# A change to a kernel

A Trainium2 kernel in Tile. Each change is traced through the code before it is run; then its result is given, and at the end why.

## The inputs

From the reference program:

~~~python
D_MODEL = 1024
BATCH = 1
SEQ = 512
DEPTH = 1
CONV_WIDTH = 512
CONV_K = 31
HGRN_HEADS = 4
HGRN_DK = 128
HGRN_DV = 128
HGRN_KW = HGRN_HEADS * HGRN_DK
HGRN_VW = HGRN_HEADS * HGRN_DV
CHUNK = 64
MEM_LEN = 256
XA_HEADS = 4
XA_HEAD_DIM = D_MODEL // XA_HEADS
N_GROUPS = 4
EXPERTS_PER_GROUP = 8
N_EXPERTS = N_GROUPS * EXPERTS_PER_GROUP
TOP_K = 2
D_FF = 512
EPS = 1e-6
ROUTER_BIAS_SCALE = 0.01
_COLS = (CONV_WIDTH, CONV_WIDTH, HGRN_KW, HGRN_KW, HGRN_VW, HGRN_VW, D_MODEL, D_MODEL)
IN_COLS = sum(_COLS)
SPLITS = [sum(_COLS[:i]) for i in range(1, len(_COLS))]
kernel_name = 'hybrid_conv_hgrn2_xattn_hmoe_layer'
_drawn_inputs = setup_inputs
def setup_inputs(seed: int = 0) -> dict:
    key = jax.random.key(seed)
    ks = iter(jax.random.split(key, 32))
    def nrm(shape, fan_in):
        return jax.random.normal(next(ks), shape, jnp.float32) * (fan_in ** -0.5)
    def gain(shape):
        return 1.0 + 0.02 * jax.random.normal(next(ks), shape, jnp.float32)
    def small(shape, scale):
        return scale * jax.random.normal(next(ks), shape, jnp.float32)
    L = DEPTH
    return {
        'x': jax.random.normal(next(ks), (BATCH, SEQ, D_MODEL), jnp.float32),
        'mem': jax.random.normal(next(ks), (BATCH, MEM_LEN, D_MODEL), jnp.float32),
        'norm_mix_g': gain((L, D_MODEL)),
        'w_in': nrm((L, D_MODEL, IN_COLS), D_MODEL),
        'conv_w': nrm((L, CONV_K, CONV_WIDTH), CONV_K),
        'conv_b': small((L, CONV_WIDTH), 0.02),
        'conv_ln_g': gain((L, CONV_WIDTH)),
        'conv_ln_b': small((L, CONV_WIDTH), 0.02),
        'conv_w_out': nrm((L, CONV_WIDTH, D_MODEL), CONV_WIDTH),
        'hgrn_lb_logits': small((L + 1, HGRN_KW), 0.5),
        'hgrn_onorm_g': gain((L, HGRN_DV)),
        'hgrn_w_out': nrm((L, HGRN_VW, D_MODEL), HGRN_VW),
        'w_mix_out': nrm((L, D_MODEL, D_MODEL), D_MODEL),
        'norm_xa_g': gain((L, D_MODEL)),
        'norm_mem_g': gain((L, D_MODEL)),
        'xa_w_q': nrm((L, D_MODEL, D_MODEL), D_MODEL),
        'xa_w_k': nrm((L, D_MODEL, D_MODEL), D_MODEL),
        'xa_w_v': nrm((L, D_MODEL, D_MODEL), D_MODEL),
        'xa_w_o': nrm((L, D_MODEL, D_MODEL), D_MODEL),
        'norm_ffn_g': gain((L, D_MODEL)),
        'router_group_w': nrm((L, D_MODEL, N_GROUPS), D_MODEL),
        'router_group_b': small((L, N_GROUPS), ROUTER_BIAS_SCALE),
        'router_expert_w': nrm((L, D_MODEL, N_EXPERTS), D_MODEL),
        'router_expert_b': small((L, N_EXPERTS), ROUTER_BIAS_SCALE),
        'moe_w_gate': nrm((L, N_EXPERTS, D_MODEL, D_FF), D_MODEL),
        'moe_w_up': nrm((L, N_EXPERTS, D_MODEL, D_FF), D_MODEL),
        'moe_w_down': nrm((L, N_EXPERTS, D_FF, D_MODEL), D_FF),
        'final_norm_g': gain((D_MODEL,)),
    }
def setup_inputs(seed=0):
    import zlib
    import numpy as np
    out = dict(_drawn_inputs(seed))
    spreads = {}
    factors = {'norm_mix_g': 3.029,
     'conv_b': 2.827,
     'conv_ln_g': 12.345,
     'conv_ln_b': 14.28,
     'hgrn_onorm_g': 5.244,
     'norm_xa_g': 8.0,
     'norm_mem_g': 4.897,
     'router_group_b': 44.264,
     'router_expert_b': 38.504,
     'final_norm_g': 9.73,
     'norm_ffn_g': 8.0}
    for name, (base, spread) in spreads.items():
        noise = np.random.default_rng([zlib.crc32(name.encode()), seed]).standard_normal(out[name].shape)
        drawn = base * np.exp(spread * noise) if base else spread * noise
        out[name] = jnp.asarray(drawn.astype(out[name].dtype))
    for name, factor in factors.items():
        out[name] = (out[name] * factor).astype(out[name].dtype)
    return out
~~~

## The kernel

This version passes the check below. Parts that the changes do not touch are left out, as marked.

~~~python
from contextlib import ExitStack
import numpy as np
import concourse.bacc as bacc
import concourse.bass as bass
import concourse.tile as tile
from concourse import bass_utils, mybir
from concourse._compat import with_exitstack
from concourse.bass import ds
F32 = mybir.dt.float32
F32R = mybir.dt.float32r
BF16 = mybir.dt.bfloat16
I32 = mybir.dt.int32
U8 = mybir.dt.uint8
AF = mybir.ActivationFunctionType
OP = mybir.AluOpType
AX = mybir.AxisListType
PSUM = bass.MemoryType.PSUM
SP, ACT, DVE = mybir.EngineType.SP, mybir.EngineType.Activation, mybir.EngineType.DVE
# ... lines 19 to 21 left out
D = 1024
NB = 4
# ... lines 24 to 27 left out
NE = 32
FF = 512
LEVELS = (64, 32, 16, 8, 4, 2, 1)
NST = 4
# ... lines 32 to 53 left out
def pe_cost(out, kw):
    n = free_size(out)
    if kw.get("lhsT") is not None and kw["lhsT"].dtype == F32R:
        return 0.42 * n if n >= 256 else 213
    return 1.68 * n if kw.get("lhsT") is not None else 110
@with_exitstack
def tile_layer(ctx, tc, x, mem, norm_mix_g, w_in, conv_w, conv_b, conv_ln_g, conv_ln_b, conv_w_out,
# ... lines 61 to 67 left out
    V, S, G, PE = meters
# ... lines 69 to 76 left out
    const = ctx.enter_context(tc.tile_pool(name="const", bufs=1))
    keep = ctx.enter_context(tc.tile_pool(name="keep", bufs=1))
    pool = ctx.enter_context(tc.tile_pool(name="pool", bufs=3))
    psum = ctx.enter_context(tc.tile_pool(name="psum", bufs=8, space=PSUM))
    ctx.enter_context(tc.manual_schedule())
    def unit(name, dt=F32):
        return pool.tile([128, 2048], dt, name=name, tag="u", bufs=16)
    def side(name):
        return pool.tile([128, 1024], F32, name=name, tag="x", bufs=2)
    def q4(name, dt=F32, tag="o"):
        return pool.tile([128, 1024], dt, name=name, tag=tag, bufs=4 if tag == "o" else 3)
    def bank(name):
        return psum.tile([128, 512], F32, name=name, tag="b")
    plan = []
    def plan_t(w, c0, ncols, nk):
        for c in range(c0, c0 + ncols, 256):
            for k in range(0, nk, 4):
                plan.append((w, k, 4, c, 256))
    def plan_n(w, c0, ncols):
        for c in range(c0, c0 + ncols, 512):
            for k in range(0, 8, 2):
                plan.append((w, k, 2, c, 512))
    raws, splits, used = [], [], [0]
    RAW, SPL, WIDE = 4, 3, 16
    extra = []
    def push_raw():
        i = len(raws)
        w, k, nk, c, n = plan[i]
        if i < WIDE:
            if i % 2 == 0:
                raws.append(unit("raw2"))
            else:
                raws.append(raws[i - 1])
# ... lines 110 to 115 left out
        raw = pool.tile([128, 1024], F32, name="raw", tag="raw", bufs=2)
        nc.sync.dma_start(out=raw.rearrange("p (k c) -> p k c", k=nk),
                          in_=w[k * 128:(k + nk) * 128, c:c + n].rearrange("(k p) c -> p k c", p=128))
        raws.append(raw)
    def push_split(lo_eng=None):
# ... lines 121 to 124 left out
        hi, lo = q4("wh", F32R, "wh"), q4("wl", F32R, "wl")
        raw = raws[i][:, i % 2 * 1024:][:, :1024] if i < WIDE else raws[i]
        S.copy(out=hi, in_=raw)
        (lo_eng or (V if i < WIDE and i % 2 else G)).tensor_tensor(out=lo, in0=raw, in1=hi.bitcast(F32), op=OP.subtract)
        splits.append(tuple(t.rearrange("p (k c) -> p k c", k=nk) for t in (hi, lo)))
# ... lines 130 to 153 left out
    def step(t):
        try:
            t[1] = next(t[0]) or 0
# ... lines 157 to 160 left out
    def drain(t=None):
        while threads if t is None else t in threads:
            step(t or threads[0])
    def start_thread(gen):
        t = [gen, 0]
        threads.append(t)
# ... lines 167 to 173 left out
        PE.matmul(ps, lhsT=a[0], rhs=b[0], start=start, stop=False)
        PE.matmul(ps, lhsT=a[0], rhs=b[1], start=False, stop=False)
        PE.matmul(ps, lhsT=a[1], rhs=b[0], start=False, stop=stop)
    def gemm_t(ncols, nk, act, n, evac, parts=1, mid=None):
        for c in range(0, ncols, 256):
            pss = [bank("pt") for _ in range(2)]
            ws = []
            for kh in range(nk // 4):
                ws.append(chunk(SPL if parts == 1 else 2))
# ... lines 183 to 205 left out
    def gemm_n(act, blocks, evac, stagger=False, mid=None, after={}):
        pss = [bank("pn") for _ in range(blocks)]
# ... lines 208 to 212 left out
        for j in range(2 if stagger else 4):
            w = chunk()
            for b in range(blocks):
# ... lines 216 to 221 left out
        if stagger:
            ws = [chunk(2), chunk(2)]
            for b in range(blocks):
                for j in range(2):
                    part(2 + j, ws[j], b)
                    if j == 0 and b == blocks - 1:
# ... lines 228 to 231 left out
                if b == blocks - 1:
# ... lines 233 to 248 left out
    xs = keep.tile([128, NB, D], F32, name="xs")
    memx = unit("memx").rearrange("p (b d) -> p b d", b=2)
# ... lines 251 to 254 left out
    for _ in range(2):
        push_raw()
    gmix = q4("gmix")
    extra.append(lambda: nc.sync.dma_start(out=gmix, in_=norm_mix_g.to_broadcast([128, D])))
    for b in range(NB):
        extra.append(lambda b=b: nc.sync.dma_start(out=xs[:, b, :], in_=x[b * 128:(b + 1) * 128, :]))
    extra.append(lambda: done.add("x"))
# ... lines 262 to 268 left out
    tmp = unit("tmp")
# ... lines 270 to 272 left out
    G.memset(tmp[:, 128:384], 0.0)
    ident = const.tile([128, 128], F32, name="ident")
    G.affine_select(ident, ones, pattern=[[1, 128]], compare_op=OP.is_equal, fill=0.0, base=0,
                    channel_multiplier=-1)
    identr = const.tile([128, 128], F32R, name="identr")
    V.tensor_copy(out=identr, in_=ident)
    onesr = const.tile([128, 128], F32R, name="onesr")
    V.tensor_copy(out=onesr, in_=ones)
    st = const.tile([128, 96], F32, name="st")
    def rsqrt_steps(v, y, t):
        V.tensor_scalar(y.bitcast(I32), v.bitcast(I32), 1, None, op0=OP.arith_shift_right)
# ... lines 284 to 286 left out
        for _ in range(3):
# ... lines 288 to 293 left out
    def rsqrt(ssq, y, t, n):
        V.tensor_scalar(ssq, ssq, 1.0 / n, EPS, op0=OP.mult, op1=OP.add)
        for _ in rsqrt_steps(ssq, y, t):
            pass
    def rsqrt_col(v, y, t, p):
        V.tensor_scalar(y.bitcast(I32), v.bitcast(I32), 1, None, op0=OP.arith_shift_right)
# ... lines 300 to 302 left out
        V.scalar_tensor_tensor(t, y, v, y, op0=OP.mult, op1=OP.mult)
# ... lines 304 to 306 left out
        V.tensor_tensor(out=y, in0=y, in1=t, op=OP.mult)
        yield
        V.scalar_tensor_tensor(t, y, v, y, op0=OP.mult, op1=OP.mult)
# ... lines 310 to 312 left out
        V.tensor_scalar(p, p, t, 1.875, op0=OP.mult, op1=OP.add)
        yield
        V.tensor_tensor(out=y, in0=y, in1=p, op=OP.mult)
        yield
    def act_pair(name, dt=F32R):
        hi = [unit(name + "h", dt) for _ in range(2)]
        lo = [unit(name + "l", dt) for _ in range(2)]
# ... lines 320 to 324 left out
        ps = bank("px")
# ... lines 326 to 328 left out
        S.copy(out=dst_h, in_=pv)
        V.tensor_tensor(out=dst_l, in0=pv, in1=dst_h.bitcast(F32), op=OP.subtract)
    memT = [unit("memT", F32R).rearrange("p (k t) -> p k t", k=8) for _ in range(2)]
    gmem = tmp[:, 1152:1160]
    pg = bank("pg")
    PE.transpose(pg[:, :8], grow[:8, :128], ident[:8, :8])
    V.tensor_copy(out=gmem, in_=pg[:, :8])
    sq = [q4("sq") for _ in range(2)]
    for b in range(2):
        S.activation(sq[b], memx[:, b, :], AF.Square, accum_out=st[:, 64 + b:65 + b])
    for k in range(8):
# ... lines 340 to 342 left out
        S.activation(memT[0][:, k, :], pk, AF.Copy, scale=gmem[:, k:k + 1])
# ... lines 344 to 347 left out
    rsqrt(st[:, 64:66], st[:, 66:68], st[:, 68:70], D)
    diag, rmem = (tmp[:, c:c + 256] for c in (1280, 1536))
    for b in range(2):
        V.tensor_scalar(diag[:, b * 128:(b + 1) * 128], ident, st[:, 66 + b:67 + b], None, op0=OP.mult)
# ... lines 352 to 354 left out
    for name, ap, n in (("cb", conv_b[0], 4), ("lng", conv_ln_g[0], 4), ("lnb", conv_ln_b[0], 4),
                        ("lb0", hgrn_lb_logits[0], 4), ("lb1", hgrn_lb_logits[1], 4), ("on", hgrn_onorm_g[0], 1),
                        ("ffn", norm_ffn_g[0], 8)):
        small.append((rows[at:at + n, :], ap.rearrange("(r p) -> r p", p=128)))
        vec_at[name] = at
        at += n
    small.append((trows[:TAPS * 4, :], conv_w.rearrange("t (c p) -> (t c) p", p=128)))
    extra.append(lambda: [nc.sync.dma_start(out=a, in_=b) for a, b in small])
# ... lines 363 to 386 left out
    PCo = const.tile([128, 4, 64], F32, name="PCo")
    tli = const.tile([1, 2 * NTL + 1], I32, name="tli")
    def prepare():
        yield from until("x")
        yield 20000
        for b in range(NB):
            sq = q4("sq")
            S.activation(sq, xs[:, b, :], AF.Square, accum_out=st[:, b:b + 1])
        rsqrt(st[:, 0:4], st[:, 4:8], st[:, 8:12], D)
        yield now() + 2500
        for b in range(NB):
            t = q4("xn")
            V.scalar_tensor_tensor(t, xs[:, b, :], st[:, 4 + b:5 + b], gmix, op0=OP.mult, op1=OP.mult)
            yield now()
            for k2 in range(2):
                sl = slice(b * 128, (b + 1) * 128)
                transposed(t, k2 * 4, hT[0][k2][:, :, sl], hT[1][k2][:, :, sl])
# ... lines 404 to 407 left out
        V.tensor_copy(out=vecs, in_=pv[:, :32])
        V.tensor_scalar(taps, pv[:, 128:128 + TAPS * 4], 0.5, None, op0=OP.mult)
        lbe = tmp[:, 384:400]
        V.tensor_tensor(out=lbe[:, 8:12], in0=vec("lb0", 0, 4), in1=vec("lb1", 0, 4), op=OP.max)
        V.tensor_tensor(out=lbe[:, 0:4], in0=vec("lb0", 0, 4), in1=lbe[:, 8:12], op=OP.subtract)
        V.tensor_tensor(out=lbe[:, 4:8], in0=vec("lb1", 0, 4), in1=lbe[:, 8:12], op=OP.subtract)
        S.activation(lbe[:, 0:8], lbe[:, 0:8], AF.Exp)
        V.tensor_tensor(out=lbe[:, 12:16], in0=lbe[:, 0:4], in1=lbe[:, 4:8], op=OP.add)
# ... lines 416 to 423 left out
        G.iota(prow, pattern=[[1, 128]], base=0, channel_multiplier=0)
        G.iota(pcol, pattern=[[0, 128]], base=0, channel_multiplier=1)
        xr = tmp[:, 768:896].bitcast(I32)
        V.tensor_tensor(out=xr, in0=pcol, in1=prow, op=OP.bitwise_xor)
        V.tensor_tensor(out=trib, in0=prow, in1=pcol, op=OP.is_ge)
        caus, half = tmp[:, 896:1024], tmp[:, 1024:1152]
        V.tensor_tensor(out=caus, in0=prow, in1=pcol, op=OP.is_gt)
        yield
        for li, m in enumerate(LEVELS):
            V.scalar_tensor_tensor(half, xr, float(m), caus, op0=OP.is_ge, op1=OP.mult)
            V.scalar_tensor_tensor(masks[:, li, :], xr, float(2 * m), half, op0=OP.is_lt, op1=OP.mult)
        V.tensor_copy(out=masks[:, 7, :], in_=ident)
        V.memset(reset, 1.0)
        for b in range(NB):
# ... lines 438 to 445 left out
        G.iota(it1, pattern=[[1, 128]], base=1, channel_multiplier=0, allow_small_or_imprecise_dtypes=True)
        G.iota(dn, pattern=[[-1, 4]], base=4, channel_multiplier=0, allow_small_or_imprecise_dtypes=True)
        V.tensor_scalar(dn, dn, BIG, None, op0=OP.mult)
        G.iota(e_row, pattern=[[1, 32]], base=0, channel_multiplier=0, allow_small_or_imprecise_dtypes=True)
        G.iota(e_col, pattern=[[0, 1]], base=0, channel_multiplier=1)
        V.tensor_scalar(base, e_row[:64], -1.0, 32.0, op0=OP.mult, op1=OP.add)
        for e in range(NST):
            V.memset(base[:, e:e + 1], 1e6 * (NST - e))
        V.tensor_scalar(kc[:, 6:7].bitcast(I32), e_col[:64], 31, None, op0=OP.bitwise_and)
        V.tensor_copy(out=kc[:, 0:1], in_=kc[:, 6:7].bitcast(I32))
        V.tensor_scalar(kc[:, 2:3], kc[:, 0:1], -1.0, 32.0, op0=OP.mult, op1=OP.add)
        V.tensor_scalar(kc[:, 3:4], kc[:, 0:1], -1e6, 1e6 * NST, op0=OP.mult, op1=OP.add)
        V.tensor_tensor(out=kc[:, 2:3], in0=kc[:, 2:3], in1=kc[:, 3:4], op=OP.max)
        V.memset(R2, 0.0)
        V.tensor_tensor(out=wr, in0=wr, in1=vec("ffn", 0, 8)[:, :, None].to_broadcast([128, 8, 36]), op=OP.mult)
    keyT = unit("keyT").rearrange("p (k t) -> p k t", k=8)
    valN = unit("valN").rearrange("p (b d) -> p b d", b=2)
    start_thread(prepare())
    first_key = []
    def ev_key(i, ps):
        if i == 0:
            first_key.append(ps)
# ... lines 468 to 473 left out
        V.tensor_tensor(out=keyT[:, i, :], in0=ps, in1=rmem, op=OP.mult)
    def ev_val(b, ps):
        S.activation(valN[:, b, c * 512:(c + 1) * 512], ps, AF.Copy, scale=st[:, 66 + b:67 + b])
# ... lines 477 to 480 left out
    def u4(name, dt=F32):
        return unit(name, dt).rearrange("p (c t) -> p c t", c=4)
    Vn2 = [side("Vn").rearrange("p (b v) -> p b v", b=2) for _ in range(2)]
    Vn = [Vn2[b // 2][:, b % 2, :] for b in range(NB)]
    gemm_n(act_h, NB, lambda b, ps: S.copy(out=Vn[b], in_=ps))
    cum, kT, qT = u4("cum"), u4("kT"), u4("qT")
    def ev_f(i, ps):
        S.activation(cum[:, i, :], ps, AF.Tanh, scale=0.5)
# ... lines 489 to 491 left out
    def ev_silu2(dst, name):
        def ev(i, ps):
            S.activation(dst[:, i, :], ps, AF.Tanh, scale=0.5)
# ... lines 495 to 500 left out
    def hgrn_state():
# ... lines 502 to 504 left out
        ssq, y, t = st[:, 16:32], st[:, 32:48], st[:, 48:64]
        sq = q4("sq")
        for b in range(NB):
            po = bank("po")
            for h in range(NH):
                sl = slice(h * 128, (h + 1) * 128)
                PE.matmul(po[:, sl], lhsT=ST[:, b, sl], rhs=Vn[b][:, sl], start=True, stop=b == 0)
                if b:
                    PE.matmul(po[:, sl], lhsT=qe[:, h, b * 128:(b + 1) * 128], rhs=hs[:, h, :],
                              start=False, stop=True)
            if b < NB - 1:
# ... lines 516 to 522 left out
                for h in range(NH):
                    sl = slice(h * 128, (h + 1) * 128)
                    PE.matmul(pst[:, sl], lhsT=kn[:, sl], rhs=Vn[b][:, sl], start=True, stop=True)
# ... lines 526 to 533 left out
            for h in range(NH):
                S.activation(sq[:, :128], oN[:, b, h * 128:(h + 1) * 128], AF.Square,
                             accum_out=ssq[:, b * 4 + h:b * 4 + h + 1])
            yield now()
        rsqrt(ssq, y, t, 4 * 128)
        V.tensor_scalar(y, y, 0.5, None, op0=OP.mult)
        for b in range(NB):
# ... lines 541 to 546 left out
        for h in range(NH):
            ps = bank("pot")
            for b in range(NB):
                PE.transpose(ps[:, b * 128:(b + 1) * 128], oN[:, b, h * 128:(h + 1) * 128], ident)
            V.scalar_tensor_tensor(gT[:, h, :], ps, vec("on", 0), gT[:, h, :], op0=OP.mult, op1=OP.mult)
            S.activation(ohl[0][:, h, :], gT[:, h, :], AF.Copy, scale=0.5)
# ... lines 553 to 555 left out
    def hgrn_scores():
# ... lines 557 to 563 left out
        G.memset(ST, 0.0)
        def scores(li, left, right, at):
            for b in range(NB):
# ... lines 567 to 584 left out
        for li, m in enumerate(LEVELS):
# ... lines 586 to 592 left out
            if prev is None:
# ... lines 594 to 609 left out
        V.tensor_tensor(out=kevb, in0=cvb[:, :, 127:128].to_broadcast([128, 16, 128]), in1=cvb, op=OP.subtract)
        S.activation(ke, ke, AF.Exp)
        yield from scores(6, prev, prev, at)
        V.tensor_copy(out=elast, in_=qe.rearrange("p c (n t) -> p (c n) t", t=128)[:, :, 127])
        V.tensor_tensor(out=qe, in0=qe, in1=qT, op=OP.mult)
        yield
        V.tensor_tensor(out=ke, in0=ke, in1=kT, op=OP.mult)
# ... lines 617 to 623 left out
        ps = bank(name)
# ... lines 625 to 628 left out
    def conv():
# ... lines 630 to 652 left out
        S.activation(mu, pmu, AF.Copy, scale=1.0 / CW)
        sq = u4("sq")
        for c in range(5):
            if c < 4:
                V.tensor_tensor(out=cv[:, c, :], in0=cv[:, c, :], in1=mu, op=OP.subtract)
                S.activation(sq[:, c, :], cv[:, c, :], AF.Square)
# ... lines 659 to 666 left out
        V.tensor_copy(out=v, in_=pvar)
        yield
        V.tensor_scalar(v, v, 1.0 / CW, EPS, op0=OP.mult, op1=OP.add)
        V.tensor_scalar(y.bitcast(I32), v.bitcast(I32), 1, None, op0=OP.arith_shift_right)
        V.tensor_scalar(y.bitcast(I32), y.bitcast(I32), -1.0, float(0x5F3759DF), op0=OP.mult, op1=OP.add)
        yield
        for _ in range(3):
# ... lines 674 to 690 left out
    for c in range(2):
        def ev_cg(i, ps):
            S.activation(uT[:, 2 * c + i, :], ps, AF.Tanh, scale=0.5)
# ... lines 694 to 704 left out
    def ev_gate(i, ps):
# ... lines 706 to 708 left out
        S.activation(gates[w][i // 4][:, i % 4, :], ps, AF.Tanh, scale=0.5)
# ... lines 710 to 713 left out
        V.scalar_tensor_tensor(t, t, 1.0, ps, op0=OP.add, op1=OP.mult)
# ... lines 715 to 717 left out
    def ev_conv(i, ps):
        t0, t1 = (gates[w][i // 4][:, i % 4, :] for w in range(2))
        V.scalar_tensor_tensor(t0, t0, 1.0, ps, op0=OP.add, op1=OP.mult)
        V.tensor_tensor(out=t0, in0=t0, in1=t1, op=OP.add)
        h, l = (mT[j][i // 4][:, i % 4, :] for j in range(2))
        S.copy(out=h, in_=t0)
        G.tensor_tensor(out=l, in0=t0, in1=h.bitcast(F32), op=OP.subtract)
# ... lines 725 to 727 left out
    h2T = [[unit("h2", F32R).rearrange("p (b k t) -> p b k t", b=4, k=4) for _ in range(2)] for _ in range(2)]
    def resid(b, c, ps, half, col):
        t = xs[:, b, c * 512:(c + 1) * 512]
        V.scalar_tensor_tensor(t, ps, half, t, op0=OP.mult, op1=OP.add)
        sq = q4("sq")
        S.activation(sq[:, :512], t, AF.Square, accum_out=st[:, col + 4 * c + b:col + 4 * c + b + 1])
    xg = [unit("xg").rearrange("p (b d) -> p b d", b=NB) for _ in range(2)]
    def gained(b, c, eng):
        eng.tensor_tensor(out=xg[c][:, b, :], in0=xs[:, b, c * 512:(c + 1) * 512], in1=gxa[:, c * 512:(c + 1) * 512],
# ... lines 737 to 739 left out
    def h2_first():
        for b in range(NB):
            gained(b, 0, G)
        yield now() + 5000
        for b in range(NB):
            h2_piece(b, 0)
            yield now()
    gemm_n(taker(mT), NB, lambda b, ps: resid(b, 0, ps, 0.5, 64))
# ... lines 748 to 754 left out
    def split_kv(h):
        t = unit("kv", F32R).rearrange("p (i two m) -> p i two m", i=4, two=2)
# ... lines 757 to 761 left out
    gemm_n(taker(mT), NB, ev_mix, stagger=True)
    drain()
    dump("x1", xs)
    rq, nrq = st[:, 80:84], st[:, 84:88]
    def rest_of_h2():
        h2_piece(3, 1)
        V.tensor_tensor(out=st[:, 64:68], in0=st[:, 64:68], in1=st[:, 68:72], op=OP.add)
        rsqrt(st[:, 64:68], rq, st[:, 72:76], D)
        V.tensor_scalar(nrq, rq, -1.0 / 16.0, None, op0=OP.mult)
        V.tensor_scalar(rq, rq, 1.0 / 16.0, None, op0=OP.mult)
    mx, sm = st[:, 0:16], st[:, 16:32]
# ... lines 773 to 776 left out
    def scores(h, q2):
        Ps = q4("P").rearrange("p (b m) -> p b m", b=4)
        for b2 in range(2):
# ... lines 780 to 789 left out
            for j in range(2):
                b = b2 * 2 + j
                S.activation(Ps[:, b, :], pv3[:, j, :], AF.Exp, scale=rq[:, b:b + 1],
                             bias=mx[:, a + j:a + j + 1], accum_out=sm[:, a + j:a + j + 1])
        V.reciprocal(sm[:, h * 4:h * 4 + 4], sm[:, h * 4:h * 4 + 4])
        V.tensor_tensor(out=Ps, in0=Ps,
                        in1=sm[:, h * 4:h * 4 + 4, None].to_broadcast([128, 4, 256]), op=OP.mult)
        return Ps
    def probs_t(h, Ps):
        PT[h] = unit("PT", F32R).rearrange("p (i c t) -> p i c t", i=2, c=2)
        for mc in range(2):
            ps = bank("ppt")
            for b in range(NB):
# ... lines 803 to 816 left out
    for h in range(NH):
        q2 = [q4("q2", F32R).rearrange("p (k t) -> p k t", k=2) for _ in range(2)]
# ... lines 819 to 830 left out
        if h > 0:
            pv_out(h - 1)
    eviews = [w.rearrange("e (p k) c -> e p (k c)", k=k) for w, k in ((moe_w_gate, 8), (moe_w_up, 8), (moe_w_down, 4))]
    heavy = [[(NE - 1 - i, 32), (NST + i, 96)] for i in range(HEAVY)]
    mids = [*range(2, NST), *range(NST + HEAVY, NST + HEAVY + MIDS)]
    light = list(range(NST + HEAVY + MIDS, NE - HEAVY))
    triple = [[(mids[i], 64), (light[2 * i], 32), (light[2 * i + 1], 32)] for i in range(len(light) // 2)]
# ... lines 838 to 844 stand in the diff
        res, s0 = [], 0
        for j, (o, cap) in enumerate(blocks[p]):
            off = 0
            while off < cap:
                n = 32 if s0 % 64 or cap - off < 64 else 64
                res.append((s0, n, j, off))
                s0, off = s0 + n, off + n
        return res
    def slots(p):
        return sum(cap for o, cap in blocks[p])
    eidx = [None] * NE
    loaded = {}
    def load_unit(src, i, name):
        u = unit(name)
# ... lines 859 to 862 left out
    def load_halves(src, i, name):
        ts = []
        for h in range(2):
            tag = HALVES[nload[0]][h]
            ts.append(pool.tile([128, 1024], F32, name=name, tag=tag, bufs={"o": 4, "x": 2, "raw": 2}.get(tag, 3)))
# ... lines 868 to 872 left out
            u, kk, n = u[kk // (n // 2)], kk % (n // 2), n // 2
        return u.rearrange("p (k c) -> p k c", k=n)[:, kk, :]
    def expert_src(which, o):
        e = o if o < NST else eidx[o]
        v = eviews[which]
        return v[e] if isinstance(e, int) else v[ds(e, 1)].rearrange("e p c -> p (e c)")
    def loader():
# ... lines 880 to 906 stand in the diff
    plT, pl = bank("plT"), bank("pl")
    rtmp = q4("rtmp")
    rat = [0]
    def rt(*shape):
        n = int(np.prod(shape))
        a = rtmp[:, rat[0]:rat[0] + n]
        rat[0] += n
# ... lines 914 to 919 left out
    def x2_t(b, half):
        ps = bank("px")
        for k in range(4):
            PE.transpose(ps[:, k * 128:(k + 1) * 128], xs[:, b, (half * 4 + k) * 128:(half * 4 + k + 1) * 128], ident)
        return ps
    def half0():
        for b in range(NB):
            ps = x2_t(b, 0)
            V.tensor_copy(out=hb0[:, :, b * 128:(b + 1) * 128], in_=ps.rearrange("p (k t) -> p k t", k=4))
            yield now()
        for k in range(4):
            PE.matmul(plT[:36, :], lhsT=wr[:, k, :], rhs=hb0[:, k, :], start=k == 0, stop=False, skip_group_check=True)
    def turned(b):
        ps = x2_t(b, 1)
        hb1[b] = q4("hb1")
        S.copy(out=hb1[b][:, 0:512], in_=ps)
    def logits(b):
        sl = slice(b * 128, (b + 1) * 128)
        for k in range(4):
            PE.matmul(plT[:36, sl], lhsT=wr[:, 4 + k, :], rhs=hb1[b][:, k * 128:(k + 1) * 128], start=False,
                      stop=k == 3, skip_group_check=True)
        S.copy(out=hb1[b][:36, 512:640], in_=plT[:36, sl])
    def logits_back(b):
        PE.transpose(pl[:, b * 36:(b + 1) * 36], hb1[b][:36, 512:640], ident[:36, :36])
    def factor(b):
        v, y, t, p = (st[:, c + b:c + b + 1] for c in (32, 36, 40, 44))
# ... lines 946 to 958 stand in the diff
    top, quota = rt(4, 8), rt(4)
    PC = rt(4, 64)
    def route(b):
        def col(t):
            return t[:, b:b + 1]
        v0, v1 = top[:, b, 0:1], top[:, b, 1:2]
        V.scalar_tensor_tensor(lg[:, b, :], pl[:, b * 36:(b + 1) * 36], st[:, 36 + b:37 + b], br,
                               op0=OP.mult, op1=OP.add)
        yield
        V.tensor_reduce(out=col(gm), in_=gl[:, b], axis=AX.X, op=OP.max)
# ... lines 969 to 971 left out
        V.tensor_reduce(out=col(kg), in_=gsel[:, b], axis=AX.X, op=OP.max)
# ... lines 973 to 977 left out
        V.max(out=top[:, b], in_=em[:, b])
        yield
        V.tensor_scalar(eq[:, b], em[:, b], v1, None, op0=OP.is_equal)
        V.tensor_scalar(col(quota), v1, v0, 1.0, op0=OP.is_equal, op1=OP.add)
# ... lines 982 to 988 left out
    def go_on(gens, n=99):
        for _ in range(n):
            for g in gens:
                next(g, None)
    def ev_o(b, ps):
        if b == 0:
            V.tensor_scalar(st[:, 32:36], st[:, 32:36], 1.0 / D, EPS, op0=OP.mult, op1=OP.add)
# ... lines 996 to 1002 left out
        if b == 2:
            go_on(ch[0:1], 4)
    def mid_o(b):
        if b == 0:
            drain()
        else:
            turned(b - 1)
# ... lines 1010 to 1018 stand in the diff
            PE.matmul(ppos[:, b * 32:(b + 1) * 32], lhsT=trib if b2 == b else onesb, rhs=Mb[:, b2, :],
                      start=b2 == 0, stop=b2 == b)
        yield
        V.tensor_tensor(out=PC[:, b, 0:32], in0=ppos[:, b * 32:(b + 1) * 32], in1=Mb[:, b], op=OP.mult)
        yield
    OHB = pool.tile([128, 1024], F32, name="OH", tag="raw", bufs=2).rearrange("p (i b s) -> p i b s", i=2, b=4)
    def one_hot(p, pc):
        OH = OHt[p] = OHB[:, p % 2]
        s0 = 0
        for o, n in blocks[p]:
            V.tensor_tensor(out=OH[:, :, s0:s0 + n], in0=it1[:, None, :n].to_broadcast([128, 4, n]),
                            in1=pc[:, :, o:o + 1].to_broadcast([128, 4, n]), op=OP.is_equal)
            s0 += n
        if s0 < 128:
            V.memset(OH[:, :, s0:], 0.0)
    def xt_rows(XT, ps, k):
        V.tensor_tensor(out=XT[:, k:k + 4, :], in0=ps.rearrange("p (k s) -> p k s", k=4),
                        in1=gfn[:, k:k + 4, None].to_broadcast([128, 4, 128]), op=OP.mult)
    def xt_tile():
        return side("XT").rearrange("p (k s) -> p k s", k=8)
    def gather(OH):
        XT = xt_tile()
        for k in range(8):
            if k % 4 == 0:
# ... lines 1043 to 1049 stand in the diff
        return XT
    OHt, XTt = {0: OHB[:, 0]}, {0: xt_tile()}
    g0 = [bank("pd") for _ in range(2)]
    def gather0(b):
        V.tensor_tensor(out=OHt[0][:, b].rearrange("p (j s) -> p j s", j=2),
                        in0=it1[:, None, :64].to_broadcast([128, 2, 64]),
# ... lines 1056 to 1062 stand in the diff
            if k == 3:
                yield
    def chain(b):
        yield from factor(b)
        yield from route(b)
        yield from positions(b)
        yield from gather0(b)
    ch = [chain(b) for b in range(NB)]
    start_thread(half0())
    gemm_n(taker(oT), NB, ev_o, stagger=True, mid=mid_o)
    turned(3)
    logits_back(2)
    go_on(ch[0:3], 2)
    go_on(ch[1:3], 2)
    go_on(ch[0:1], 1)
    go_on(ch[1:2], 1)
    logits(3)
    go_on(ch[2:4], 2)
    go_on(ch[1:4], 2)
# ... lines 1082 to 1098 stand in the diff
            nc.sync.dma_start(out=out[b * 128:(b + 1) * 128, :], in_=xs[:, b, :])
        return
    for b in range(NB):
        PE.matmul(ppos[:, 128:160], lhsT=onesb, rhs=Mb[:, b, :], start=b == 0, stop=b == NB - 1)
    pcnt = bank("pcnt")
    for b in range(NB):
        for j in range(2):
            PE.matmul(pcnt[j * 32:(j + 1) * 32, :1], lhsT=Mb[:, b, :], rhs=onesb[:, :1], start=b == 0, stop=b == NB - 1)
    def order():
# ... lines 1108 to 1111 left out
        V.tensor_scalar(krk, krow, kc[:, 1:2], 0.0, op0=OP.is_gt, op1=OP.add, accum_out=kc[:, 4:5])
        for j in range(2):
            sl = slice(j * 32, (j + 1) * 32)
            V.tensor_scalar(R2[sl, sl], e_row[sl, :], kc[sl, 4:5], None, op0=OP.is_equal)
        V.tensor_copy(out=kc[:, 5:6], in_=pcnt[:64, :1])
    def combine_weights():
        ex, c0 = rt(4), rt(4)
        V.tensor_tensor(out=gex, in0=gl, in1=gm[:, :, None].to_broadcast([128, 4, 4]), op=OP.subtract)
        V.tensor_tensor(out=em, in0=em, in1=top[:, :, 0:1].to_broadcast([128, 4, 32]), op=OP.subtract)
        V.tensor_scalar(em, em, -1000.0, None, op0=OP.max)
        V.tensor_tensor(out=ex, in0=top[:, :, 1], in1=top[:, :, 0], op=OP.subtract)
# ... lines 1123 to 1125 left out
        V.tensor_reduce(out=gs, in_=gex, axis=AX.X, op=OP.add)
        V.scalar_tensor_tensor(c0, ex, 1.0, gs, op0=OP.add, op1=OP.mult)
        V.reciprocal(c0, c0)
        V.tensor_tensor(out=em, in0=em, in1=Mb, op=OP.mult)
        V.tensor_tensor(out=PC[:, :, 32:64], in0=em, in1=c0[:, :, None].to_broadcast([128, 4, 32]), op=OP.mult)
# ... lines 1131 to 1134 left out
        V.tensor_copy(out=ids, in_=pid[0:1, 0:32])
        return pid
    def ordered():
        pct = bank("pct")
        for b in range(NB):
            PE.transpose(pct[:64, b * 128:(b + 1) * 128], PC[:, b, :], ident)
        pcs = q4("pcs")
        S.copy(out=pcs[:64, :512], in_=pct[:64, :])
        ppc = bank("ppc")
        for b in range(NB):
            PE.matmul(ppc[:, b * 64:(b + 1) * 64], lhsT=pcs[:64, b * 128:(b + 1) * 128], rhs=R2, start=True, stop=True)
        V.tensor_copy(out=PCo, in_=ppc[:, :256].rearrange("p (b e) -> p b e", b=4))
    def past_caps(pid):
# ... lines 1148 to 1151 left out
        V.memset(capr[:, NST:NST + HEAVY], 96.0)
        V.memset(capr[:, NST + HEAVY + MIDS:], 32.0)
        V.tensor_tensor(out=crow, in0=pid[0:1, 32:64], in1=capr, op=OP.subtract)
        for i in range(4):
            V.tensor_scalar(nx[:, i, :], crow, float(128 * i), None, op0=OP.is_gt)
        V.tensor_tensor(out=nx[:, 0:2, :], in0=nx[:, 0:2, :], in1=nx[:, 2:4, :], op=OP.add)
        V.tensor_tensor(out=nex, in0=nx[:, 0, :], in1=nx[:, 1, :], op=OP.add)
# ... lines 1159 to 1161 left out
        jt, to, tb, tc_ = (tf[:, i * NTL:(i + 1) * NTL] for i in range(4))
        V.tensor_copy(out=jt, in_=e_row[0:1, :NTL])
        V.tensor_tensor(out=dv, in0=endx[:, None, :].to_broadcast([1, NTL, 32]),
                        in1=jt[:, :, None].to_broadcast([1, NTL, 32]), op=OP.is_le)
        V.tensor_reduce(out=to, in_=dv, axis=AX.X, op=OP.add)
        V.tensor_scalar(to, to, float(NE - 1), None, op0=OP.min)
        V.tensor_tensor(out=dv, in0=dv, in1=nex[:, None, :].to_broadcast([1, NTL, 32]), op=OP.mult)
        V.tensor_reduce(out=tb, in_=dv, axis=AX.X, op=OP.add)
        V.tensor_tensor(out=tb, in0=jt, in1=tb, op=OP.subtract)
        V.tensor_scalar(tb, tb, 128.0, None, op0=OP.mult)
        V.tensor_tensor(out=dv, in0=to[:, :, None].to_broadcast([1, NTL, 32]),
                        in1=e_row[0:1, None, :].to_broadcast([1, NTL, 32]), op=OP.is_equal)
        V.tensor_tensor(out=dv, in0=dv, in1=capr[:, None, :].to_broadcast([1, NTL, 32]), op=OP.mult)
        V.tensor_reduce(out=tc_, in_=dv, axis=AX.X, op=OP.add)
# ... lines 1176 to 1183 stand in the diff
            PE.transpose(ps[:, b * 128:(b + 1) * 128], OH[:, b, :], ident)
# ... lines 1185 to 1205 stand in the diff
        ps = bank("pg")
        for k in range(8):
            for s0, n, j, off in segments(p):
                w = rows_of(ws[j][k // 4], k % 4, 4)
                PE.matmul(ps[s0:s0 + n, :], lhsT=XT[:, k, s0:s0 + n], rhs=w, start=k == 0, stop=k == 7)
            if mid and k == 2:
                mid()
        return ps
    def hidden(sg, hd, n=128):
        ph = bank("ph")
        for k in range(4):
            PE.transpose(ph[:, k * n:(k + 1) * n], sg[:n, k::4], ident[:n, :n])
        S.copy(out=hd[:, :4 * n], in_=ph[:, :4 * n])
    def weighted(pys, wsl, n=128):
        yh, yl = q4("yh", F32R, "wh"), q4("yl", F32R, "wl")
        for hf in range(2):
            sl = slice(hf * 512, (hf + 1) * 512)
            S.activation(yh[:n, sl], pys[hf][:n], AF.Copy, scale=wsl[:n])
            V.scalar_tensor_tensor(yl[:n, sl], pys[hf][:n], wsl[:n], yh[:n, sl].bitcast(F32),
                                   op0=OP.mult, op1=OP.subtract)
        return yh[:n], yl[:n]
    def down(p, hd):
        nw = slots(p)
        ws = loaded[p, 2]
        pys = [bank("py") for _ in range(2)]
        segs = segments(p)
        order = [(k, hf, sg) for k in range(4) for hf in range(2) for sg in segs]
        if p == nblk - 1:
            order = [u for sg in segs for u in order if u[0] < 2 and u[2] == sg] + \
                [u for u in order if u[0] > 1 and u[2] == segs[0]] + [u for u in order if u[0] > 1 and u[2] != segs[0]]
        for k, hf, (s0, n, j, off) in order:
            w = rows_of(ws[j][k // 2], k % 2, 2)[:, hf * 512:(hf + 1) * 512]
            PE.matmul(pys[hf][s0:s0 + n, :], lhsT=hd[:, k * nw + s0:k * nw + s0 + n], rhs=w, start=k == 0, stop=k == 3)
        return weighted(pys, WS[p], nw)
    def combine(oht, y, after=None):
        for b in range(NB):
            for hf in range(2):
                ps = bank("pc")
# ... lines 1244 to 1252 stand in the diff
    def past_block(j):
        oj = nc.values_load(tli[0:1, ds(j, 1)], engines=[SP, DVE], min_val=0, max_val=NE - 1)
        bj = nc.values_load(tli[0:1, ds(j + NTL, 1)], engines=[DVE], min_val=0, max_val=T)
# ... lines 1256 to 1264 stand in the diff
        XT = gather(OH)
# ... lines 1266 to 1274 stand in the diff
            for k in range(8):
                w = ws[which][k // 4].rearrange("p (k c) -> p k c", k=4)[:, k % 4, :]
                PE.matmul(ps, lhsT=XT[:, k, :], rhs=w, start=k == 0, stop=k == 7)
# ... lines 1278 to 1285 stand in the diff
            ps = bank("py")
            for k in range(4):
                w = ws[2][k // 2].rearrange("p (k c) -> p k c", k=2)[:, k % 2, hf * 512:(hf + 1) * 512]
                PE.matmul(ps, lhsT=hd[:, k * 128:(k + 1) * 128], rhs=w, start=k == 0, stop=k == 3)
            pys.append(ps)
        combine(oht, weighted(pys, wsl[:, 0:1]))
    def gain_rows(row):
        gfin = q4("gfin")
        for hf in range(2):
            ps = bank("pgf")
            PE.matmul(ps, lhsT=ident[0:1, 0:1].to_broadcast([1, 128]), rhs=row[:, hf * 512:(hf + 1) * 512],
                      start=True, stop=True)
            S.copy(out=gfin[:, hf * 512:(hf + 1) * 512], in_=ps)
# ... lines 1299 to 1306 stand in the diff
        if p == nblk - 1:
# ... lines 1308 to 1341 stand in the diff
    def norm2(b):
        v, t1, y, t = (st[:, c + b:c + b + 2] for c in (0, 4, 8, 12))
        V.scalar_tensor_tensor(v, t1, 1.0, v, op0=OP.mult, op1=OP.add)
        yield
        V.tensor_scalar(v, v, 1.0 / D, EPS, op0=OP.mult, op1=OP.add)
        yield
        yield from rsqrt_steps(v, y, t)
    fin = [norm2(0), norm2(2)]
# ... lines 1350 to 1356 stand in the diff
            S.activation(rb, rb, AF.Copy, scale=a)
        nc.sync.dma_start(out=out[b * 128:(b + 1) * 128, :], in_=rb)
# ... lines 1359 to 1367 stand in the diff
    go_on(fin[0:1], 5)
    go_on(fin, 12)
    store(0)
    store(1)
    go_on(fin)
    store(2)
    store(3)
# ... lines 1375 to 1378 left out
def kernel(**inputs):
    nc = bacc.Bacc("TRN2", target_bir_lowering=False, num_devices=1)
    arrays, aps = {}, []
    for name in INPUTS:
        a = np.ascontiguousarray(inputs[name])
        arrays[f"in_{name}_dram"] = a
        aps.append(nc.dram_tensor(f"in_{name}_dram", a.shape, mybir.dt.from_np(a.dtype), kind="ExternalInput").ap())
# ... lines 1386 to 1390 left out
~~~

## The check

Each version is built for the chip and then run in the instruction-level simulator with its race detector on. The run must end, and the outputs must be finite and agree with the reference within bounds. A version can fail by a data race, a semaphore race, a deadlock, NaN or inf, wrong values, a read of memory that it has not written, or a refusal by the build. The simulator fills memory that was never written with NaN and refuses most reads of bytes that still belong to an earlier tile. Tile gives a tile its slot at its first write; tiles of one tag take their slots in the order in which the code first writes them, while other ready work may be reordered; a deadlock over slots is found when the kernel is built.

## Change 1, to the kernel above

~~~diff
--- before.py
+++ after.py
@@ -838,7 +838,7 @@
     rest = [(o, 64) for o in mids[len(triple):]]
     rest = [rest[i:i + 2] for i in range(0, len(rest), 2)]
     t, h, r = (iter(v) for v in (triple, heavy, rest[::-1]))
-    blocks = [[(0, 64), (1, 64)]] + [next({"t": t, "h": h, "r": r}[c]) for c in "thtrhtrhtrhrt"]
+    blocks = [[(0, 64), (1, 64)]] + [next({"t": t, "h": h, "r": r}[c]) for c in "tthrhtrhtrhrt"]
     assert sorted(o for blk in blocks for o, cap in blk) == list(range(NE))
     nblk = len(blocks)
     def segments(p):
@@ -880,27 +880,29 @@
         for p, blk in enumerate(blocks):
             for w in range(3):
                 loaded[p, w] = [[] for _ in blk]
-            order = [(w, i, j) for w in range(3) for i in range(2) for j in range(len(blk))]
-            for w, i, j in sorted(order, key=lambda u: p == 1 and blk[u[2]][0] >= NST):
-                o = blk[j][0]
+        for p, blk in enumerate(blocks):
+            order = [(p, w, i, j) for w in range(3) for i in range(2) for j in range(len(blk))]
+            if p == 1:
+                order = order[0::3] + EARLY + order[1::3] + order[2::3]
+            for q, w, i, j in order:
+                if p > 1 and (q, w, i, j) in EARLY:
+                    continue
+                o = blocks[q][j][0]
                 if o >= NST and eidx[o] is None:
                     eidx[o] = nc.values_load(ids[0:1, o:o + 1], engines=[SP], min_val=0, max_val=NE - 1)
                 load = load_halves if nload[0] in HALVES else load_unit
-                loaded[p, w][j].append(load(expert_src(w, o), i, "w" + "gud"[w]))
+                loaded[q, w][j].append(load(expert_src(w, o), i, "w" + "gud"[w]))
                 yield
+    EARLY = [(2, 0, 0, 0), (2, 0, 1, 0)]
     loads, nload, HALVES = loader(), [0], {
-        12: ("wh", "wl"), 15: ("wh", "wl"), 16: ("o", "x"), 17: ("o", "raw")}
+        14: ("wh", "wl"), 17: ("wh", "wl"), 18: ("o", "x"), 19: ("o", "raw")}
     def load_ahead(n):
         while nload[0] < min(n, 6 * NE):
             next(loads)
             nload[0] += 1
-    hn = [unit("hn").rearrange("p (b d) -> p b d", b=2) for _ in range(2)]
     hb0 = unit("hb").rearrange("p (k t) -> p k t", k=4)
-    for t in (*hn, hb0):
-        G.memset(t[:, 0, 0:1], 0.0)
-    def hblk(b):
-        return hn[b // 2][:, b % 2, :]
-    for i in range(2, 10, 2):
+    G.memset(hb0[:, 0, 0:1], 0.0)
+    for i in range(2, 12, 2):
         extra.append(lambda i=i: load_ahead(i))
     gemm_n(taker(oT), NB, lambda b, ps: resid(b, 0, ps, 1.0, 32),
            after={0: lambda: probs_t(3, Ps[3]), 1: lambda: pv_out(3)})
@@ -946,13 +948,6 @@
         V.scalar_tensor_tensor(v, y, 1.0 / D, v, op0=OP.mult, op1=OP.add)
         yield
         yield from rsqrt_col(v, y, t, p)
-    def normed(b, eng):
-        perm = xs[:, b, :].rearrange("p (q k) -> p k q", k=8)
-        h = hblk(b).rearrange("p (k q) -> p k q", k=8)
-        if eng is S:
-            S.activation(h, perm, AF.Copy, scale=st[:, 36 + b:37 + b])
-        else:
-            eng.tensor_scalar(h, perm, st[:, 36 + b:37 + b], None, op0=OP.mult)
     gl, el = lg[:, :, 0:4], lg[:, :, 4:36]
     gm, gs, gsel, gex, kg = rt(4), rt(4), rt(4, 4), rt(4, 4), rt(4)
     em, eq, rank = rt(4, 32), rt(4, 32), rt(4, 32)
@@ -1010,9 +1005,6 @@
         if b > 1:
             logits_back(b - 2)
             go_on(ch[0:1] if b == 2 else ch[1:3], 6)
-        if b == 2:
-            normed(0, S)
-            normed(1, G)
     ppos = bank("ppos")
     def positions(b):
         for b2 in range(b + 1):
@@ -1043,7 +1035,7 @@
                 ps = bank("pd")
             sl = slice(k % 4 * 128, k % 4 * 128 + 128)
             for b in range(NB):
-                PE.matmul(ps[:, sl], lhsT=hblk(b)[:, k * 128:(k + 1) * 128], rhs=OH[:, b, :],
+                PE.matmul(ps[:, sl], lhsT=xs[:, b, k::8], rhs=OH[:, b, :],
                           start=b == 0, stop=b == NB - 1)
             if k % 4 == 3:
                 xt_rows(XT, ps, k - 3)
@@ -1056,7 +1048,7 @@
                         in1=PC[:, b, 0:2, None].to_broadcast([128, 2, 64]), op=OP.is_equal)
         yield
         for k in range(8):
-            PE.matmul(g0[k // 4][:, k % 4 * 128:k % 4 * 128 + 128], lhsT=hblk(b)[:, k * 128:(k + 1) * 128],
+            PE.matmul(g0[k // 4][:, k % 4 * 128:k % 4 * 128 + 128], lhsT=xs[:, b, k::8],
                       rhs=OHt[0][:, b, :], start=b == 0 and k % 4 == 0, stop=b == NB - 1, skip_group_check=True)
             if b == NB - 1 and k % 4 == 3:
                 xt_rows(XTt[0], g0[k // 4], k - 3)
@@ -1082,17 +1074,15 @@
     logits_back(3)
     go_on(ch[0:4], 1)
     go_on(ch[2:4], 4)
-    normed(2, S)
     go_on(ch[2:4], 1)
     go_on(ch[2:3], 1)
     go_on(ch[1:2])
-    normed(3, S)
     go_on(ch[3:4], 3)
     go_on(ch[2:4], 2)
     go_on(ch[2:3], 1)
     go_on(ch[3:4], 6)
     go_on(ch[2:4])
-    load_ahead(18)
+    load_ahead(20)
     dump("x2", xs)
     if upto < 2:
         for b in range(NB):
@@ -1176,8 +1166,11 @@
         V.tensor_tensor(out=tb, in0=tb, in1=tc_, op=OP.add)
         V.tensor_copy(out=tli[:, 0:2 * NTL], in_=tf[:, NTL:3 * NTL])
         V.tensor_copy(out=tli[:, 2 * NTL:], in_=endx[:, NE - 1:NE])
-    acc = xs
-    Y, OHT, WS = {}, {}, {}
+    accs = [unit("acc").rearrange("p (b d) -> p b d", b=2) for _ in range(2)]
+    begun = []
+    Y, OHT, WS, RS = {}, {}, {}, {}
+    def acc(b):
+        return accs[b // 2][:, b % 2, :]
     def turned_oh(OH):
         ps = bank("pst")
         for b in range(NB):
@@ -1185,21 +1178,25 @@
         oht = q4("oht", F32R)[:, :512]
         S.copy(out=oht, in_=ps)
         return oht
-    def sides(p):
+    def slot_cols(p, n):
         OH = OHt[p]
-        OHT[p] = turned_oh(OH)
-        n = len(blocks[p])
         wc = pool.tile([128, 16], F32, name="wc", tag="wc", bufs=2).rearrange("p (b j) -> p b j", b=4)
-        for j, (o, cap) in enumerate(blocks[p]):
+        for j in range(n):
+            o = blocks[p][j][0]
             V.tensor_copy(out=wc[:, :, j:j + 1], in_=PCo[:, :, 32 + o:33 + o])
+        V.tensor_copy(out=wc[:, :, n:n + 1], in_=st[:, 36:40, None])
         pw = bank("pw")
         for s0 in range(0, slots(p), 64):
             for b in range(NB):
-                PE.matmul(pw[s0:s0 + 64, 0:n], lhsT=OH[:, b, s0:s0 + 64], rhs=wc[:, b, 0:n], start=b == 0, stop=b == NB - 1)
+                PE.matmul(pw[s0:s0 + 64, 0:n + 1], lhsT=OH[:, b, s0:s0 + 64], rhs=wc[:, b, 0:n + 1],
+                          start=b == 0, stop=b == NB - 1)
         wsl = pool.tile([128, 8], F32, name="wsl", tag="wsl", bufs=6)
-        for s0, n, j, off in segments(p):
-            V.tensor_copy(out=wsl[s0:s0 + n, 0:1], in_=pw[s0:s0 + n, j:j + 1])
-        WS[p] = wsl[:, 0:1]
+        V.tensor_copy(out=wsl[:slots(p), 1:2], in_=pw[:slots(p), n:n + 1])
+        RS[p] = wsl[:, 1:2]
+        if n:
+            for s0, m, j, off in segments(p):
+                V.tensor_copy(out=wsl[s0:s0 + m, 0:1], in_=pw[s0:s0 + m, j:j + 1])
+            WS[p] = wsl[:, 0:1]
     def proj(p, which, mid=None):
         ws = loaded[p, which]
         XT = XTt[p]
@@ -1244,9 +1241,10 @@
                 sl = slice(hf * 512, (hf + 1) * 512)
                 for i in range(2):
                     PE.matmul(ps, lhsT=oht[:y[i].shape[0], b * 128:(b + 1) * 128], rhs=y[i][:, sl], start=i == 0, stop=i == 1)
-                V.tensor_tensor(out=acc[:, b, sl], in0=ps, in1=acc[:, b, sl], op=OP.add)
+                V.tensor_tensor(out=acc(b)[:, sl], in0=ps, in1=acc(b)[:, sl] if begun else xs[:, b, sl], op=OP.add)
                 if after:
                     after(b, hf)
+        begun.append(1)
     def past(ntile):
         with tc.For_i(0, ntile, 1) as j:
             past_block(j)
@@ -1256,9 +1254,11 @@
         ej = nc.values_load(ids[0:1, ds(oj, 1)], engines=[SP], min_val=0, max_val=NE - 1)
         it6 = q4("it6", tag="wh")
         G.iota(it6[:, :640], pattern=[[1, 640]], base=1, channel_multiplier=0, allow_small_or_imprecise_dtypes=True)
-        pj = pool.tile([128, 8], F32, name="pj", tag="wsl", bufs=6)
+        pj = pool.tile([128, 16], F32, name="pj", tag="wc", bufs=2)
+        pjw = pj[:, 4:12].rearrange("p (b j) -> p b j", j=2)
         V.tensor_copy(out=pj[:, 0:4, None], in_=PCo[:, :, ds(oj, 1)])
-        V.tensor_copy(out=pj[:, 4:8, None], in_=PCo[:, :, ds(oj + 32, 1)])
+        V.tensor_copy(out=pjw[:, :, 0:1], in_=PCo[:, :, ds(oj + 32, 1)])
+        V.tensor_copy(out=pjw[:, :, 1:2], in_=st[:, 36:40, None])
         OH = pool.tile([128, 1024], F32, name="OH", tag="raw", bufs=2)[:, :512].rearrange("p (b s) -> p b s", b=4)
         V.tensor_tensor(out=OH, in0=it6[:, ds(bj, 128)][:, None, :].to_broadcast([128, 4, 128]),
                         in1=pj[:, 0:4, None].to_broadcast([128, 4, 128]), op=OP.is_equal)
@@ -1266,9 +1266,9 @@
         oht = turned_oh(OH)
         pw = bank("pw")
         for b in range(NB):
-            PE.matmul(pw[:, :1], lhsT=OH[:, b, :], rhs=pj[:, 4 + b:5 + b], start=b == 0, stop=b == NB - 1)
+            PE.matmul(pw[:, :2], lhsT=OH[:, b, :], rhs=pjw[:, b, :], start=b == 0, stop=b == NB - 1)
         wsl = pool.tile([128, 8], F32, name="wsl", tag="wsl", bufs=6)
-        V.tensor_copy(out=wsl[:, 0:1], in_=pw[:, :1])
+        V.tensor_copy(out=wsl[:, 0:2], in_=pw[:, :2])
         ws = [[load_unit(v[ds(ej, 1)].rearrange("e p c -> p (e c)"), i, "w") for i in range(2)] for v in eviews]
         def proj1(which):
             ps = bank("pg")
@@ -1278,8 +1278,8 @@
             return ps
         t = q4("sghd")
         sg, hd = t[:, :512], t[:, 512:]
-        S.activation(sg, proj1(0), AF.Silu)
-        V.tensor_tensor(out=sg, in0=proj1(1), in1=sg, op=OP.mult)
+        S.activation(sg, proj1(0), AF.Silu, scale=wsl[:, 1:2])
+        V.scalar_tensor_tensor(sg, proj1(1), wsl[:, 1:2], sg, op0=OP.mult, op1=OP.mult)
         hidden(sg, hd)
         pys = []
         for hf in range(2):
@@ -1299,8 +1299,9 @@
         return gfin
     def known():
         counts.append(ordered_ids())
+        slot_cols(0, 0)
         combine_weights()
-        load_ahead(36)
+        load_ahead(28)
     counts = []
     order()
     for p in range(nblk):
@@ -1308,34 +1309,41 @@
             grow = q4("grow", tag="wl")[0:1, :]
             nc.scalar.dma_start(out=grow, in_=final_norm_g[None, :])
             ntile = nc.values_load(tli[0:1, 2 * NTL:2 * NTL + 1], min_val=0, max_val=NTL)
-        load_ahead(6 * sum(len(blk) for blk in blocks[:p + 1]) + 16 if p else 18)
+        if p > 1:
+            load_ahead(6 * sum(len(blk) for blk in blocks[:p + 1]) + 16)
         if p and p + 1 < nblk:
             one_hot(p + 1, PCo)
         t = q4("sghd")
         sg, hd = t[:, :512], t[:, 512:]
         n = slots(p)
-        S.activation(sg[:n], proj(p, 0, None if p else known)[:n], AF.Silu)
+        pg = proj(p, 0, None if p else known)
+        S.activation(sg[:n], pg[:n], AF.Silu, scale=RS[p][:n])
         if p:
             combine(OHT[p - 1], Y[p - 1])
+        if p == 1:
+            load_ahead(46)
         if p == nblk - 1:
-            sides(p)
+            OHT[p] = turned_oh(OHt[p])
             gfin = gain_rows(grow)
         pu = proj(p, 1)
-        V.tensor_tensor(out=sg[:n], in0=pu[:n], in1=sg[:n], op=OP.mult)
+        V.scalar_tensor_tensor(sg[:n], pu[:n], RS[p][:n], sg[:n], op0=OP.mult, op1=OP.mult)
         if p:
             if p + 1 < nblk:
                 XTt[p + 1] = gather(OHt[p + 1])
+                slot_cols(p + 1, len(blocks[p + 1]))
             hidden(sg, hd, n)
             if p < nblk - 1:
-                sides(p)
+                OHT[p] = turned_oh(OHt[p])
             Y[p] = down(p, hd)
         else:
             ordered()
             hidden(sg, hd, n)
             one_hot(p + 1, PCo)
-            sides(p)
+            OHT[p] = turned_oh(OHt[p])
+            slot_cols(p, len(blocks[p]))
             Y[p] = down(p, hd)
             XTt[p + 1] = gather(OHt[p + 1])
+            slot_cols(p + 1, len(blocks[p + 1]))
             past_caps(counts[0])
     past(ntile)
     res = [unit("res").rearrange("p (b d) -> p b d", b=2) for _ in range(2)]
@@ -1350,7 +1358,7 @@
     def store(b):
         rb, a = res[b // 2][:, b % 2, :], st[:, 8 + b:9 + b]
         if b == 3:
-            V.scalar_tensor_tensor(rb, acc[:, b, :], a, gfin, op0=OP.mult, op1=OP.mult)
+            V.scalar_tensor_tensor(rb, acc(b), a, gfin, op0=OP.mult, op1=OP.mult)
         elif b == 1:
             V.tensor_scalar(rb, rb, a, None, op0=OP.mult)
         else:
@@ -1359,9 +1367,9 @@
     def last(b, hf):
         sl = slice(hf * 512, (hf + 1) * 512)
         t = q4("sq", tag="wl")
-        S.activation(t[:, :512], acc[:, b, sl], AF.Square, accum_out=st[:, 4 * hf + b:4 * hf + b + 1])
+        S.activation(t[:, :512], acc(b)[:, sl], AF.Square, accum_out=st[:, 4 * hf + b:4 * hf + b + 1])
         if b < 3:
-            G.tensor_tensor(out=res[b // 2][:, b % 2, sl], in0=acc[:, b, sl], in1=gfin[:, sl], op=OP.mult)
+            G.tensor_tensor(out=res[b // 2][:, b % 2, sl], in0=acc(b)[:, sl], in1=gfin[:, sl], op=OP.mult)
         if b * 2 + hf >= 5:
             go_on(fin[0:1], 2 if b == 2 else 1)
     combine(OHT[nblk - 1], Y[nblk - 1], last)
~~~

### Trace

1. The hunks, in order.
- `blocks` string: block 2 becomes a triple, block 3 a heavy.
- `loader`: new order for p == 1 with `EARLY`; `HALVES` keys move by 2; `hn` (two tag "u" tiles), its memsets and `hblk` go; preload 8 → 10 units.
- `normed` and its four calls go; both gathers take `lhsT=xs[:, b, k::8]`.
- `load_ahead(18)` → 20.
- `acc = xs` → two new "u" tiles `accs`.
- `sides` → `slot_cols` (one more PSUM column, `RS`) plus separate `turned_oh`.
- `combine` reads `xs` the first time, `acc(b)` afterwards.
- `past_block`: `pj` moves to tag "wc", `pw[:, :2]`, scale on Silu and up.
- `known`: `slot_cols(0, 0)`, load 36 → 28; the loop loads at p > 1, and 46 at p == 1.
- Tail reads `acc(b)`.

2. Block string. Old: t×5, h×4, r×4. New "tthrhtrhtrhrt": t×5, h×4, r×4. 2 + 15 + 8 + 7 = 32 experts, so one rest block holds a single expert; with `rest[::-1]` it is the first r, block 4. The assert holds.

3. Loader, by index. Block 0: loads 0–11. Block 1 has 18 entries, j innermost, so `order[0::3]` is j = 0. `mids` begins with 2, 3, so `blocks[1][0][0]` = 2 and `blocks[2][0][0]` = 3, both below `NST` = 4. Loads 12–17 are expert 2, 18–19 are `EARLY` (expert 3 gate, i = 0 then 1), 20–25 and 26–31 the two light experts. `load_ahead(20)` therefore needs no `ids`. Load 20 is first issued in `known`, after `ordered_ids()` writes `ids`. At p == 2 the two `EARLY` entries are skipped and `loaded[2, 0][0]` already holds i = 0, 1 in order. The first loop creates all lists beforehand.

4. Are weights loaded before `proj` indexes them? p = 0 ends at 28 loads. `proj(1, 0)` needs gate entries 12, 13, 20, 21, 26, 27: all below 28, exactly. `load_ahead(46)` precedes `proj(1, 1)`, which needs 28, 29. At p = 2: 6·(2+3+3) + 16 = 64 ≥ 48. No list is short.

5. `HALVES`. 14 and 17 take "wh"/"wl" (3 slots each): expert 2 up i0 and down i1, read in p = 1. `Y[0]` takes the third slot of each. `Y[1]` needs one back; load 14 is released after `proj(1, 1)` and `Y[0]` after `combine` at p = 1, both ahead of `down(1)`. Load 19 holds the second "raw" slot beside `OHB` until `proj(2, 0)`; the next printed "raw" tile is in `past_block`. Load 18 holds one of two "x" slots until `proj(2, 0)`, so XT has one slot: `XTt[1]` is written after `proj(0, 1)` frees `XTt[0]`, `XTt[2]` after `proj(1, 1)`. On "o", loads 18 and 19 hold two of four. At p = 0 `rtmp` and `sghd` take the rest; `pcs` then needs `rtmp` or another freed. In the old order the same two "o" halves (16, 17) lived to `down(1)`, and whether `rtmp` is read in `past_caps` lies in lines left out. At p = 1: two halves, `oht0`, `sghd1` make four; `oht1` follows `combine`, which frees `oht0`. At p = 2: two halves, `oht1`, `sghd2` make four, and the halves go at `proj(2, 0)`. The printed "o" tiles fit.

6. Tag "u", 16 slots, first written in code order. Unit loads up to index 27: 28 − 4 halves = 24 tiles. `accs` are first written in `combine` at p = 1, after load 27 and before load 28. Loads 0–11 are freed by p = 0 compute, which needs none of 20–27. Live when `accs` are written: 12, 13, 15, 16, 20–27, twelve tiles, of which 12, 13, 20, 21, 26, 27 go at `proj(1, 0)`, issued earlier on PE. Six remain, plus two `accs`: 8. Loads 28–31 bring 12; 32–35 fill 16; later ones stall on SP until `proj(1, 1)` and `down(1)` free eight more. `proj(2, 0)` needs 32–35 only (gate i0, i1 for j = 1, 2), which fit. Steady state has 14 slots for weights, the count `hn` left before. During the preload, ten units replace eight plus two `hn`. The final `res` pair joins `accs` when the weights are spent. No cycle appears.

7. Column mapping. `normed` wrote `h[p, k, q] = xs[p, q*8 + k]·r`, so `hblk(b)[:, k*128:(k+1)*128]` held columns k, k+8, … That is `xs[:, b, k::8]` without r: 128 fp32 columns, step 8, in one partition. The Trainium skill, "TensorE: Matmul & The Clock Gate", limits column step only for fast weight load, which fp32 does not use. `hidden` also feeds PE a strided fp32 operand, `sg[:n, k::4]`. The factor r is per token, hence per slot, hence per output partition of `proj`: Silu(r·g) through `scale`, and (r·u)·sg through the pointer scalar. One PSUM tensor input each.

8. Is `xs` still x2 at each gather? No instruction writes `xs` in the MoE part now; `combine` writes `acc(b)`. The first `combine` (p = 1) covers b 0–3, hf 0–1 with `in1=xs`, so all of `accs` is written before `begun` is set. `past` and the last `combine` accumulate onto it. `gather0(b)` follows `resid` of block b through tile dependencies.

9. `slot_cols(0, 0)`. `wc[:, :, 0:1]` gets `st[:, 36:40]`, written by `factor`. `OHt[0]` is complete after `gather0`. `pw[0:64, 0:1]` and `pw[64:128, 0:1]` are two groups. The Trainium skill, "PSUM — Partial Sum Buffer", says a first matmul clears bits per bank and quadrant written, so they stay independent; both are column tiles. `wsl[:128, 1:2]` is copied; `RS[0]` exists when `proj` returns. Empty slots give r = 0 and XT = 0, finite. A one-column fp32 matmul had its like in the old `pw[:, :1]`. The bank is taken mid-`proj`; its DVE copy depends on nothing later on PE.

10. General n. n + 1 ≤ 4 columns fit `j` = 4. The single-expert block has 64 slots: `wsl[:64]` written, `RS[p][:64]` and `wsl[:n]` read. `st[:, 36:40]` must survive: `norm2` uses columns 0–15, `last` 0–7. "wsl": about two live of six.

11. `OHB` halves. `one_hot(p + 1)` overwrites half (p+1)%2, whose readers `gather`, `slot_cols`, `turned_oh(OHt[p − 1])` were traced earlier; Tile orders the write after them. `slot_cols(p + 1)` follows `one_hot(p + 1)` in both branches, and `ordered()` writes `PCo` first. The last block gets its columns at p = nblk − 2.

12. `past_block`. `pj[:, 4:12]` is filled as (weight, r) per b; columns 12–15 are never read. `wsl[:, 0:2]` is written before both uses.

13. Weighing. No printed line shows a fault. The riskiest places are the slot order on "u" and "o", on "u" closed by `load_ahead(46)` standing after `combine`, and the strided `lhsT=xs[:, b, k::8]`. A slot deadlock from tiles in omitted lines stays possible. The version is expected to pass.

Verdict before the run: it passes the check (chance of passing: 80 in 100).

### Result

The version passed the check.

## Why change 1 passed

A near version read memory that it had not written, or went out of bounds:

~~~text
RuntimeError: Attempt to read data for psum tensor pw_5421 (id: 266) accessed memory that's potentially conflicting with
  - pc_5335 (line 89, id: 258)
~~~

From that version to this one:

~~~diff
--- before.py
+++ after.py
@@ -1192,5 +1192,5 @@
                           start=b == 0, stop=b == NB - 1)
         wsl = pool.tile([128, 8], F32, name="wsl", tag="wsl", bufs=6)
-        V.tensor_copy(out=wsl[:, 1:2], in_=pw[:, n:n + 1])
+        V.tensor_copy(out=wsl[:slots(p), 1:2], in_=pw[:slots(p), n:n + 1])
         RS[p] = wsl[:, 1:2]
         if n:
~~~

The place most open to a fault is the new copy of the per-slot factor in `slot_cols`. The matmuls run `for s0 in range(0, slots(p), 64)` and write `pw[s0:s0 + 64, 0:n + 1]`, so only partitions below `slots(p)` are written. The counts give 2 + 15 + 8 = 25 experts, leaving 7 for four rest blocks; `rest[::-1]` puts the single expert first, at block 4, with 64 slots. All other blocks have 128. The line `V.tensor_copy(out=wsl[:slots(p), 1:2], in_=pw[:slots(p), n:n + 1])` reads only written partitions, and `RS[p][:n]` is cut to the same count.

The near version copied `pw[:, n:n + 1]`: for block 4, partitions 64–127 of column 1, which no matmul of that tile wrote. The message names a `pw` read conflicting with `pc_5335`, a tile of the same tag "b" from `combine`; it does not name the block, likely 4. The rule is the check's: most reads of bytes still belonging to an earlier tile are refused. The old `sides` was protected by copying only `segments(p)` ranges. On a chip those stale values would likely go unused, since the loop reads `RS[p][:n]` (not run); the simulator pass settles nothing there.

The trace in hindsight. Step 10 decided it: for the single-expert block, found in step 2, "`wsl[:64]` written, `RS[p][:64]` … read". It did not state the matching read of `pw[:64]`, and step 13 ranked slot order and the strided `lhsT` above this line.

Step 6 is false at "free eight more": loads 14 and 17 are halves, so `proj(1, 1)` frees units 15, 22, 23, 28, 29 and `down(1)` frees 16, 24, 25, 30, 31, ten in all. Its counts 8, 12 and 16 stand: the six listed (15, 16, 22–25) plus two `accs`, then four loads twice. 

Step 5 rested on left-out lines for `rtmp`; step 6 ignored unprinted "u" tiles. The result settles the slot deadlock doubt and the build's acceptance of `xs[:, b, k::8]`.

To carry over. When a change adds a copy out of a PSUM tile whose matmuls cover a partition range that varies per block, compare the copy's partitions with the written ones for the smallest block.
